# A change to a kernel

A Trainium2 kernel in Tile. Each change is traced through the code before it is run; then its result is given, and at the end why.

## The inputs

From the reference program:

~~~python
D_MODEL = 1024
BATCH = 1
SEQ = 512
DEPTH = 2
MLA_HEADS = 4
QK_NOPE_DIM = 128
QK_ROPE_DIM = 64
QK_HEAD_DIM = QK_NOPE_DIM + QK_ROPE_DIM
V_HEAD_DIM = 128
Q_LORA_RANK = 256
KV_LORA_RANK = 128
ROPE_THETA = 10000.0
SB_HEADS = 4
SB_HEAD_DIM = 128
D_FF = 2816
CONV_WIDTH = 3
BLOCK_Q = 128
SUB = 16
N_SUB = BLOCK_Q // SUB
EPS = 1e-6
N_MOD = 6
MLA_WIDTH = MLA_HEADS * V_HEAD_DIM
SB_WIDTH = SB_HEADS * SB_HEAD_DIM
IN_SPLITS = (Q_LORA_RANK, KV_LORA_RANK, QK_ROPE_DIM, SB_WIDTH, SB_WIDTH, SB_WIDTH, D_MODEL, D_MODEL)
D_IN = sum(IN_SPLITS)
IN_SPLIT_POINTS = [sum(IN_SPLITS[:i + 1]) for i in range(len(IN_SPLITS) - 1)]
kernel_name = "hybrid_mla_stickbreak_convffn_adaln"
_drawn_inputs = setup_inputs
def setup_inputs(seed: int = 0) -> dict:
    key = jax.random.key(seed)
    ks = jax.random.split(key, 24)
    f32 = jnp.float32
    def nrm(k, shape, scale):
        return jax.random.normal(k, shape, f32) * scale
    def gain(k, n):
        return 1.0 + 0.02 * jax.random.normal(k, (DEPTH, n), f32)
    return {
        "x": nrm(ks[0], (BATCH, SEQ, D_MODEL), 1.0),
        "c": nrm(ks[1], (BATCH, D_MODEL), 1.0),
        "positions": jnp.broadcast_to(jnp.arange(SEQ, dtype=jnp.int32)[None, :], (BATCH, SEQ)),
        "w_ada": nrm(ks[2], (DEPTH, D_MODEL, N_MOD * D_MODEL), 0.5 * D_MODEL ** -0.5),
        "b_ada": nrm(ks[3], (DEPTH, N_MOD * D_MODEL), 0.02),
        "g_norm1": gain(ks[4], D_MODEL),
        "w_in": nrm(ks[5], (DEPTH, D_MODEL, D_IN), D_MODEL ** -0.5),
        "b_in": nrm(ks[6], (DEPTH, D_IN), 0.02),
        "g_q_lat": gain(ks[7], Q_LORA_RANK),
        "w_uq": nrm(ks[8], (DEPTH, Q_LORA_RANK, MLA_HEADS * QK_HEAD_DIM), Q_LORA_RANK ** -0.5),
        "g_kv_lat": gain(ks[9], KV_LORA_RANK),
        "w_ukv": nrm(ks[10], (DEPTH, KV_LORA_RANK, MLA_HEADS * (QK_NOPE_DIM + V_HEAD_DIM)), KV_LORA_RANK ** -0.5),
        "g_q_head": gain(ks[11], QK_HEAD_DIM),
        "g_k_head": gain(ks[12], QK_HEAD_DIM),
        "w_branch_mla": nrm(ks[13], (DEPTH, MLA_WIDTH, D_MODEL), MLA_WIDTH ** -0.5),
        "w_branch_sb": nrm(ks[14], (DEPTH, SB_WIDTH, D_MODEL), SB_WIDTH ** -0.5),
        "w_out": nrm(ks[15], (DEPTH, D_MODEL, D_MODEL), D_MODEL ** -0.5),
        "g_norm2": gain(ks[16], D_MODEL),
        "w_up": nrm(ks[17], (DEPTH, D_MODEL, 2 * D_FF), D_MODEL ** -0.5),
        "w_conv": nrm(ks[18], (DEPTH, CONV_WIDTH, 2 * D_FF), CONV_WIDTH ** -0.5),
        "b_conv": nrm(ks[19], (DEPTH, 2 * D_FF), 0.02),
        "w_down": nrm(ks[20], (DEPTH, D_FF, D_MODEL), D_FF ** -0.5),
    }
def setup_inputs(seed=0):
    import zlib
    import numpy as np
    out = dict(_drawn_inputs(seed))
    spreads = {}
    factors = {'g_norm1': 8.0,
     'b_in': 7.96,
     'g_q_lat': 8.0,
     'g_kv_lat': 8.0,
     'g_q_head': 8.0,
     'g_k_head': 8.0,
     'g_norm2': 6.948,
     'b_conv': 7.325}
    for name, (base, spread) in spreads.items():
        noise = np.random.default_rng([zlib.crc32(name.encode()), seed]).standard_normal(out[name].shape)
        drawn = base * np.exp(spread * noise) if base else spread * noise
        out[name] = __import__('jax').numpy.asarray(drawn.astype(out[name].dtype))
    for name, factor in factors.items():
        out[name] = (out[name] * factor).astype(out[name].dtype)
    return out
~~~

## The kernel

This version passes the check below. Parts that the changes do not touch are left out, as marked.

~~~python
import heapq
import numpy as np
import concourse.bass as bass
import concourse.tile as tile
from concourse import mybir
from concourse._compat import with_exitstack
F32 = mybir.dt.float32
F32R = mybir.dt.float32r
I32 = mybir.dt.int32
AF = mybir.ActivationFunctionType
ALU = mybir.AluOpType
P = 128
S = 512
D = 1024
KC = D // P
DEPTH = 2
NH = 4
ROPE = 64
QK = 192
EPS = 1e-6
DFF = 2816
NF = DFF // P
FH = NF // 2
NEG = -1.0e30
SBS = 128.0 ** -0.5
MAGIC = 12582912.0
C_BADA, C_G1, C_G2 = 0, 48, 56
C_BLAT, C_BQ, C_BK, C_BGM, C_BGS = 64, 68, 72, 76, 84
C_GLAT, C_GQ, C_GK = 92, 95, 97
C_BV = 99
C_WC, C_BC = 103, 103 + 3 * 2 * NF
NCOL = C_BC + 2 * NF
UNITS = 237
NAMES = ("xT", "wstream", "wada", "cols", "cvec", "pos", "freqs")
class View:
    def __init__(self, t, p, c, dt, wide=0):
        self.t, self.p, self.c, self.dt, self.wide = t, p, c, dt, wide
    def __getitem__(self, k):
        if not isinstance(k, tuple):
            k = (k, slice(None))
        r = []
        for s, (a, b) in zip(k, (self.p, self.c)):
            lo, hi, _ = s.indices(b - a)
            r.append((a + lo, a + hi))
        return View(self.t, r[0], r[1], self.dt)
    def as_(self, dt):
        return View(self.t, self.p, self.c, dt)
    def f32(self):
        return self.as_(F32)
    def spread(self, n):
        return View(self.t, self.p, self.c, self.dt, n)
    @property
    def n(self):
        return self.c[1] - self.c[0]
    def real(self):
        ap = self.t.mem[self.p[0]:self.p[1], self.c[0]:self.c[1]]
        if self.dt != self.t.dt:
            ap = ap.bitcast(self.dt)
        if self.wide:
            ap = ap.to_broadcast([self.p[1] - self.p[0], self.wide])
        return ap
class Slot:
    def __init__(self, tag, dt, n):
        self.tag, self.dt, self.n = tag, dt, n
        self.mem = None
        self.log = []
        self.users = []
        self.index = -1
class Op:
    __slots__ = ("eng", "name", "kw", "cost", "prio", "need", "succ", "table", "start", "slots", "end", "left", "seq", "alt", "taken")
class Program:
    AFTER = {"pe": 200.0, "act": 145.0, "dve": 130.0, "pool": 160.0, "dma": 2000.0, "adma": 2600.0}
    def __init__(self, tags):
        self.tags = tags
        self.ops = []
        self.bias = 0
    def slot(self, tag, n=S, dt=F32):
        t = Slot(tag, dt, n)
        self.tags[tag]["queue"].append(t)
        return View(t, (0, P), (0, n), dt)
    def add(self, eng, name, cost, table=None, writes=(), reads=(), alt=None, **kw):
        o = Op()
        o.alt, o.taken = alt, False
# ... lines 84 to 86 left out
        o.succ, o.slots, o.need = [], [], set()
        for v, w in [(v, False) for v in reads] + [(v, True) for v in writes]:
            t = v.t
            whole = self.tags[t.tag]["psum"]
            for q, qw, qp, qc in t.log:
                if not (w or qw) and (not whole or q.eng == eng):
                    continue
                if whole or (qp[0] < v.p[1] and v.p[0] < qp[1] and qc[0] < v.c[1] and v.c[0] < qc[1]):
                    if q is not o:
# ... lines 96 to 106 left out
    def order(self):
# ... lines 108 to 126 left out
        def push(time, o):
            nonlocal seq
            seq += 1
            when = time + (1150.0 if o.eng in ("dma", "adma") else 0.0)
            if o.eng in ("act", "dve", "pool"):
                engines[o.eng]["soon"][o] = when
            heapq.heappush(events, (when, seq, "ready", o))
        wanting = []
        def wants(o):
            return o.left == 1 and any(self.tags[t.tag]["psum"] and t.users[0] is o and t.mem is None and t.index < 0 for t in o.slots)
        def release(o, time):
            o.left -= 1
            if o.left == 0:
                push(time, o)
            elif wants(o):
                heapq.heappush(wanting, (o.prio, o.seq, o))
                banks(time)
        def banks(time):
            tg = self.tags["ps"]
            while wanting and tg["used"] < tg["bufs"]:
                o = heapq.heappop(wanting)[2]
                t = next(t for t in o.slots if self.tags[t.tag]["psum"])
                tg["used"] += 1
                t.index = tg["free"].pop(0)
                release(o, time)
        def grant(tg, time):
# ... lines 153 to 155 left out
            while tg["next"] < len(tg["queue"]) and tg["used"] < tg["bufs"]:
                t = tg["queue"][tg["next"]]
                tg["next"] += 1
                if not t.users:
                    continue
                tg["used"] += 1
                t.index = tg["free"].pop(0)
                for o in waiting.get(t, []):
                    release(o, time)
        win = {"n": 0, "busy": 0.0, "over": 0.0, "slow": True}
        def clock(time):
            n = int(time // self.WINDOW)
            while win["n"] < n:
                share = win["busy"] / self.WINDOW
                win["slow"] = share < (0.75 if win["slow"] else 0.39)
                win["n"] += 1
                win["busy"], win["over"] = win["over"], 0.0
            return 2.0 if win["slow"] else 1.0
        def spend(a, b):
            edge = (win["n"] + 1) * self.WINDOW
            win["busy"] += min(b, edge) - a
            win["over"] += max(0.0, b - edge)
# ... lines 178 to 185 left out
        while events:
# ... lines 187 to 192 left out
            elif kind == "end":
# ... lines 194 to 200 left out
                for q in o.succ:
# ... lines 202 to 205 left out
                    elif wants(q):
                        heapq.heappush(wanting, (q.prio, q.seq, q))
                        banks(time)
            for name, e in engines.items():
                while e["free"] <= time:
                    while e["ready"] and e["ready"][0][2].taken:
# ... lines 212 to 221 left out
                    if o is None:
# ... lines 223 to 225 left out
                        cost = o.cost
                    if any(q.prio < o.prio - self.MARGIN and t - time < self.HOLD * cost for q, t in e["soon"].items()):
                        if not other:
                            heapq.heappush(e["ready"], (o.prio, o.seq, o))
                        break
                    if other:
                        heapq.heappop(e["spare"])
                        o.eng, o.name, o.cost, o.kw = o.alt
                    o.taken = True
                    cost = o.cost
                    if name == "pe":
# ... lines 237 to 253 left out
    LEAD = 600
    NEAR = 30
    YIELD = 250.0
    MARGIN = 15
    HOLD = 0.3
    WINDOW = 4096 / 1.2
    def pick(self, e):
        r = e["ready"]
        first = r[0][2]
        if not first.table or first.table == e["table"] or e["table"] is None:
            return heapq.heappop(r)[2]
        best = None
        for it in r:
            o = it[2]
            lead = self.LEAD if o.table else self.NEAR
            if not o.taken and o.table in (None, e["table"]) and o.prio - first.prio < lead and (best is None or it < best):
                best = it
        if best is None:
            return heapq.heappop(r)[2]
        r.remove(best)
        heapq.heapify(r)
        return best[2]
TABLES = {"le": "natural_log_exp_and_others", "sg": "sigmoid_and_others", "si": "silu_and_others"}
TABLE_OF = {AF.Exp: "le", AF.Ln: "le", AF.Sigmoid: "sg", AF.Silu: "si", AF.Sin: "si"}
LAST = 3
FIRST = 4
EARLY = 4
AHEAD = 1
FILLS = 5
EVERY = 4
GATES = 8
BIAS_E = 100
BIAS_R = 250
BIAS_T = 60
BIAS_W = 80
BIAS_S = 60
BIAS_A = 40
BIAS_F = 400
TICKS = {"gm": 1, "bm": 2, "gs": 1, "bs": 2, "up": 1, "down": 1}
class Unit:
    def __init__(self, hi, lo):
        self.parts = hi, lo
    def block(self, n, b, wide=1):
        v = self.parts[n][b // 4]
        return v[:, b % 4 * P:(b % 4 + wide) * P]
@with_exitstack
def trunk_kernel(ctx, tc, keys, xT, wstream, wada, cols, cvec, pos, freqs, out):
    nc = tc.nc
    sizes = {"s": 90, "raw": 3, "sm": 32, "ps": 8, "const": 64}
    tags = {k: {"bufs": v, "psum": k == "ps", "queue": []} for k, v in sizes.items()}
    R = Program(tags)
    def slot(n=S, dt=F32, tag="s"):
        return R.slot(tag, n, dt)
    def bank():
        return R.slot("ps")
    def small(n, dt=F32):
        return R.slot("sm", n, dt)
    def is_psum(v):
        return tags[v.t.tag]["psum"]
    def act(o, i, func, scale=None, bias=None, accum=None, alone=False):
        kw = dict(out=o, in_=i, func=func)
        reads, writes = [i], [o]
        cost = (51 if is_psum(i) else 93) + 0.834 * o.n + 5
        if scale is not None:
            kw["scale"] = scale
            if isinstance(scale, View):
                reads.append(scale)
                cost += 93
        if bias is not None:
            kw["bias"] = bias
            if isinstance(bias, View):
                reads.append(bias)
                cost += 93
        if accum is not None:
            kw["accum_out"] = accum
            cost += 50
            writes.append(accum)
        alt = None
        if accum is None and not alone and func in (AF.Copy, AF.Identity):
            akw = dict(out=o, in0=i, scalar1=1.0 if scale is None else scale, scalar2=bias, op0=ALU.mult)
            if bias is not None:
                akw["op1"] = ALU.add
            alt = ("dve", "tensor_scalar", 66 + (1.041 if is_psum(i) or is_psum(o) else 0.52) * o.n
                   + 60 * (len(reads) - 1), akw)
        R.add("act", "activation", cost, TABLE_OF.get(func), writes, reads, alt, **kw)
    def tt(o, a, b, op, eng="dve"):
        cost = 69 + 1.041 * o.n if eng == "dve" else 147 + 2.1 * o.n
        R.add(eng, "tensor_tensor", cost + 4, None, [o], [a, b], out=o, in0=a, in1=b, op=op)
    def ts(o, a, s1, op0, s2=None, op1=None, eng="dve"):
        reads = [a] + [s for s in (s1, s2) if isinstance(s, View)]
        cost = 62 + (1.041 if is_psum(a) else 0.52) * o.n + 60 * (len(reads) - 1)
        if eng == "pool":
            cost = 160 + 1.02 * o.n
        kw = dict(out=o, in0=a, scalar1=s1, scalar2=s2, op0=op0)
        if op1 is not None:
            kw["op1"] = op1
        R.add(eng, "tensor_scalar", cost + 4, None, [o], reads, **kw)
    def stt(o, a, s, b, op0, op1):
        reads = [a, b] + ([s] if isinstance(s, View) else [])
        R.add("dve", "scalar_tensor_tensor", 129 + 1.041 * o.n + 4, None, [o], reads, out=o, in0=a, scalar=s, in1=b,
              op0=op0, op1=op1)
    def mm(o, w, r, start, stop, skip=False):
        n = o.n
        cost = max(n / 2.4, 106.7) + 10.3 if r.dt == F32R else 2 * max(2 * n / 2.4 + 4.6, 111.0)
        kw = dict(out=o, lhsT=w, rhs=r, start=start, stop=stop)
        if skip:
            kw["skip_group_check"] = True
        R.add("pe", "matmul", cost + 3, None, [o], [w, r], **kw)
    def dma(o, i, nbytes, writes=(), reads=(), eng="dma"):
        R.add(eng, "dma_start", max(nbytes / 360.0 + 10, 480.0) if eng == "dma" else 420.0, None, writes, reads, out=o, in_=i)
    def load(v, src, eng="dma"):
        dma(v, src, (v.p[1] - v.p[0]) * v.n * 4, writes=[v], eng=eng)
    def const(n, dt=F32):
        return R.slot("const", n, dt)
    def memset(v, x):
        R.add("pool", "memset", 142.0, None, [v], [], ap=v, constant=x)
    def select(o, i, cmp, fill, step, chan):
        R.add("pool", "affine_select", 244.0, None, [o], [i], out=o, in_=i, compare_op=cmp, fill=fill, base=0,
              pattern=[[step, P]], channel_multiplier=chan)
    def rounded(src):
        r = const(P, F32R)
        ts(r, src, 1.0, ALU.mult)
        return r
    masks = {}
    cosr, sinr = const(S), const(S)
    colt = [const(NCOL) for _ in range(DEPTH)]
    posv, freq = slot(dt=I32)[:, :P], slot()[:, 0:1]
    load(posv, pos, "adma")
    load(freq, freqs, "adma")
    row = R.slot("raw", D)[0:1]
    load(row, cvec, "adma")
    act(row, row, AF.Silu)
    load(colt[0], cols[0], "adma")
    xs = [slot() for _ in range(KC)]
    for k in range(KC):
        load(xs[k], xT[k])
    cact = const(D)
    ones = const(P)
    memset(ones, 1.0)
    epsc = const(4)
    memset(epsc[:, 0:1], EPS)
    memset(epsc[:, 1:2], QK * EPS)
    memset(epsc[:, 2:3], float(np.pi / 2))
    ident = const(P)
    select(ident, ones, ALU.is_equal, 0.0, -1, 1)
    masks["ident"] = rounded(ident)
    mods = [const(64) for _ in range(DEPTH)]
    for n in range(2):
        ps = bank()
        c = slice(n * S, n * S + S)
        mm(ps, ones[0:1], row[:, c], True, True)
        R.bias = BIAS_S
        act(cact[:, c], ps, AF.Copy)
        R.bias = 0
    def make_masks():
        zer, scr, negm = (slot()[:, :P] for _ in range(3))
        memset(zer, 0.0)
        memset(negm, -1.0)
        select(scr, zer, ALU.is_ge, NEG, -1, 1)
        masks["causal"] = rounded(scr)
        select(scr, zer, ALU.is_gt, NEG, 1, -1)
        masks["strict"] = rounded(scr)
        masks["neg"] = rounded(negm)
        select(scr, negm, ALU.is_ge, 0.0, -1, 1)
        masks["tri"] = rounded(scr)
    def sums(sq):
        ps = bank()
        n = sq.p[1] - sq.p[0]
        for i in range(sq.n // P):
            mm(ps[:, i:i + 1], sq[:, i * P:i * P + P], ones[0:n, 0:1], True, True)
        return ps[:, 0:sq.n // P]
    def rsqrt_cols(sq, div, eps):
        t = sums(sq)
        n = t.n
        v, r, q = small(n), small(n), small(n)
        act(r, t, AF.Ln, scale=1.0 / div, bias=epsc[:, eps:eps + 1])
        act(r, r, AF.Exp, scale=-0.5)
        ts(v, t, -0.5 / div, ALU.mult, -0.5 * (EPS, QK * EPS)[eps], ALU.add)
        tt(q, r, r, ALU.mult)
        tt(q, q, v, ALU.mult)
        stt(r, q, 1.5, r, ALU.add, ALU.mult)
        return r
    def across(col):
        ps = bank()
        for i in range(col.n):
            mm(ps[:, i * P:(i + 1) * P], col[:, i:i + 1].spread(P), ident, True, True)
        return ps[:, 0:col.n * P]
    def split(src):
        hi, lo = slot(dt=F32R), slot(dt=F32R)
        act(hi, src, AF.Copy)
        tt(lo, src, hi.f32(), ALU.subtract)
        return hi, lo
    def square(acc, k, x, c=slice(0, S)):
        if k == 0:
            act(acc[:, c], x[:, c], AF.Square)
            return
        sq = slot()[:, c]
        act(sq, x[:, c], AF.Square)
        tt(acc[:, c], acc[:, c], sq, ALU.add)
    def norm(acc):
        return across(rsqrt_cols(acc, D, 0))
    def rsqrt_wide(sq, div):
        ps = bank()
        mm(ps, ones, sq, True, True)
        r = slot()
        rsqrt_of(ps, div, r, slot())
        return r
    def rsqrt_of(ps, div, r, q):
        act(r, ps, AF.Ln, scale=1.0 / div, bias=epsc[:, 0:1])
        act(r, r, AF.Exp, scale=-0.5)
        stt(q, ps, div * EPS, r, ALU.add, ALU.mult)
        stt(q, q, -0.5 / div, r, ALU.mult, ALU.mult)
        stt(r, q, 1.5, r, ALU.add, ALU.mult)
    def modulate(l, i, k, x, r, h, c=slice(0, S)):
        s = mods[l][:, 48 + 8 * i + k:49 + 8 * i + k]
        sh = mods[l][:, 24 * i + k:24 * i + k + 1]
        t = slot()[:, c]
        hi, lo = (p[:, c] for p in h)
        stt(t, x[:, c], s, r, ALU.mult, ALU.mult)
        act(hi, t, AF.Identity, bias=sh)
        stt(lo, t, sh, hi.f32(), ALU.add, ALU.subtract)
        return hi, lo
    def pair():
        return slot(dt=F32R), slot(dt=F32R)
    HALF = (slice(0, S // 2), slice(S // 2, S))
    def residual(xs, tiles, prods, gate, acc):
        ps = [[], []]
        def close(i):
            for m, p in zip(tiles, ps[i]):
                x = xs[m][:, HALF[i]]
                stt(x, p, gate[:, m:m + 1], x, ALU.mult, ALU.add)
                square(acc, m, xs[m], HALF[i])
            return norm(acc[:, HALF[i]])
# ... lines 487 to 494 left out
    def grouped(l, i, xs, r, later, blocks, banks, kk=KC):
        h = [pair() for _ in range(kk)]
        for n in range(2):
            c = HALF[n]
# ... lines 499 to 507 left out
    def ada_tile(l, m):
        o = mods[l][:, m:m + 1]
        part = small(1)
        for half in range(2):
            raw = slot()
            load(raw, wada[l, m, half])
            dst = (part, o)[half]
            first = (colt[l][:, C_BADA + m:C_BADA + m + 1], part)[half]
            c = cact[:, half * S:(half + 1) * S]
            R.add("dve", "tensor_tensor_reduce", 134 + 1.041 * S, None, [raw, dst], [raw, c, first], out=raw, in0=raw,
                  in1=c, scale=1.0, scalar=first, op0=ALU.mult, op1=ALU.add, accum_out=dst)
        ada_gain(l, m, o)
    def ada_gain(l, m, o):
        j, k = divmod(m, 8)
        if j in (1, 4):
            i = j // 4
            g = (C_G1, C_G2)[i] + k
            d = 48 + 8 * i + k
            stt(mods[l][:, d:d + 1], o, 1.0, colt[l][:, g:g + 1], ALU.add, ALU.mult)
    def ada_rest():
        for l in range(DEPTH):
            for m in range(16 if l == 0 else 0, 48):
                ada_tile(l, m)
                yield
    bg = [None]
    ticking = [True]
    def tick():
        if bg[0] is not None and next(bg[0], "end") == "end":
            bg[0] = None
    def unit(*key, w=D, eng="dve"):
        u = len(keys)
        keys.append(key)
        raw = slot(D, tag="raw")
        load(raw[:, :w], wstream[u][:, :w])
        hi, lo = [], []
        for a, b in [(a, min(a + S, w)) for a in range(0, w, S)]:
            hi.append(slot(dt=F32R)[:, :b - a])
            lo.append(slot(dt=F32R)[:, :b - a])
            act(hi[-1], raw[:, a:b], AF.Copy)
            tt(lo[-1], raw[:, a:b], hi[-1].f32(), ALU.subtract, eng)
        for _ in range(TICKS.get(key[0], 0) if ticking[0] else 0):
            tick()
        return Unit(hi, lo)
    def mm3(ps, w, b, r, first, last, skip=False):
        mm(ps, w.block(0, b), r[0], first, False, skip)
        mm(ps, w.block(0, b), r[1], False, False, skip)
        mm(ps, w.block(1, b), r[0], False, last, skip)
    def mtile(rhs, *key):
        w = unit(*key)
        ps = bank()
        for k in range(8):
            mm3(ps, w, k, rhs[k], k == 0, k == 7)
        return ps
    def rope_tables():
# ... lines 562 to 568 left out
        for stage in (2.0 ** 12, 1.0):
            ts(k, a, float(1.0 / (two_pi * stage)), ALU.mult, MAGIC, ALU.add)
            ts(k, k, -MAGIC, ALU.add)
            for c in (c1, c2, c3):
                stt(a, k, -c * stage, a, ALU.mult, ALU.add)
        pif = float(np.nextafter(np.float32(np.pi), np.float32(0)))
        ts(a, a, pif, ALU.min, -pif, ALU.max)
        act(k, a, AF.Abs)
        act(k, k, AF.Sin, scale=-1.0, bias=epsc[:, 2:3])
        act(a, a, AF.Sin)
        R.bias = BIAS_R
        for q in range(4):
            for o, t, f in ((cosr, k, 1.0), (sinr, a, -1.0 if q % 2 else 1.0)):
                for i in range(4):
                    act(o[32 * q:32 * q + 32, i * P:i * P + P], t[32 * i:32 * i + 32], AF.Copy, scale=f)
    def rotate(x, gain):
        t, u, v = slot(), slot(), slot()
        stt(u, x, gain, sinr, ALU.mult, ALU.mult)
        stt(t, x, gain, cosr, ALU.mult, ALU.mult)
        for a in range(0, P, 32):
            b = a ^ 32
            act(v[a:a + 32], u[b:b + 32], AF.Copy)
        tt(t, t, v, ALU.add)
        return t
    def latents(l, us):
        cl = colt[l]
        lat = []
        for grp, div in (((0, 1), 256), ((2,), 128)):
# ... lines 597 to 603 left out
            for m in grp:
                t = slot()
                stt(t, us[m], cl[:, C_GLAT + m:C_GLAT + m + 1], r, ALU.mult, ALU.mult)
                lat.append(split(t))
        t = slot()
        act(t[0:64], us[3][0:64], AF.Square)
        rsq = t[0:64]
        t = rotate(us[3], cl[:, C_GK + 1:C_GK + 2])
        hi, low = slot(dt=F32R), pair()
        act(hi, t, AF.Copy)
        for i in range(2):
            a, b = slice(64 * i, 64 * i + 64), slice(64 - 64 * i, 128 - 64 * i)
            tt(low[i][a], t[a], hi[a].f32(), ALU.subtract)
            ts(low[i][b], hi[b].f32(), 0.0, ALU.mult)
        return lat, rsq, (hi, low)
    def packed():
        a = [slot(dt=F32R) for _ in range(5)]
        v = {}
        for n in range(2):
            v[0, n] = a[n]
            v[1, n] = a[2 + n][:, 0:384]
            v[3, n] = a[2 + n][:, 384:512]
            v[2, n] = a[4][:, 256 * n:256 * n + 256]
        groups = [(a[0], a[1]), (a[2], a[3]), (a[4][:, 0:256], a[4][:, 256:512])]
        return v, groups
    def flip(o, i):
        R.add("pe", "transpose", 60.0, None, [o], [i, ident], out=o, in_=i, identity=ident)
    def mla_proj(l, hd, lat, rsq, heads):
        cl = colt[l]
        even = hd % 2 == 0
        w = unit("head", l, hd, w=896 if even else 384)
        gq, gqr = cl[:, C_GQ:C_GQ + 1], cl[:, C_GQ + 1:C_GQ + 2]
        gk = cl[:, C_GK:C_GK + 1]
        pk = bank()
        mm3(pk, w, 4 if even else 2, lat[2], True, True)
        sqk = slot()
        act(sqk, pk, AF.Square)
        kh = slot(dt=F32R), slot(dt=F32R)
        act(kh[0], pk, AF.Copy, scale=gk)
        stt(kh[1], pk, gk, kh[0].f32(), ALU.mult, ALU.subtract)
        pq = bank()
        for k in range(2):
# ... lines 646 to 648 left out
        if even:
# ... lines 650 to 654 left out
            t = rotate(pr, gqr)
            both = pair()
            for i in range(2):
                a, b = slice(64 * i, 64 * i + 64), slice(64 - 64 * i, 128 - 64 * i)
                act(both[i][a], t[a], AF.Copy)
                tt(both[i][b], t[a], both[i][a].f32(), ALU.subtract)
            heads["r"] = both, sqr
        both, sqr = heads["r"]
        a = slice(64 * (hd % 2), 64 * (hd % 2) + 64)
        sqn = slot()
        act(sqn, pq, AF.Square)
        tt(sqn[a], sqn[a], sqr[a], ALU.add)
        qh = slot(dt=F32R), slot(dt=F32R)
        act(qh[0], pq, AF.Copy, scale=gq)
        stt(qh[1], pq, gq, qh[0].f32(), ALU.mult, ALU.subtract)
        yield
        rqs = rsqrt_cols(sqn, 1.0, 1)
        if even:
            vals = []
            for g in range(2):
                pv = bank()
                for i in range(2):
                    b = slice((2 * g + i) * P, (2 * g + i) * P + P)
                    o = pv[:, 256 * i:256 * i + 256]
                    mm(o, lat[2][0][:, b], w.block(0, 5, 2), True, False)
                    mm(o, lat[2][0][:, b], w.block(1, 5, 2), False, False)
                    mm(o, lat[2][1][:, b], w.block(0, 5, 2), False, True)
                vals.append(split(pv))
            heads["v"] = vals
        vals = heads["v"]
        vv = [[vals[j // 2][n][:, 256 * (j % 2) + P * (hd % 2):][:, :P] for j in range(4)] for n in range(2)]
        heads[hd] = qh, both[hd % 2], kh, vv, rqs, rks
        yield
    def mla_attend(hd, heads, krh, ys):
        qh, rh, kh, vv, rqs, rks = heads.pop(hd)
        p3, p20, p1 = slot(), slot(), slot()
        pv_ = {3: p3, 2: p20[:, 0:384], 0: p20[:, 384:512], 1: p1[:, 0:256]}
        for i in range(4):
            b = slice(i * P, i * P + P)
            L = (i + 1) * P
            sc = bank()
            o = sc[:, :L]
            n = 0
            for qa, ka in ((qh[0], kh[0]), (qh[0], kh[1]), (qh[1], kh[0]), (rh, krh[0]), (rh, krh[1][hd % 2])):
                mm(o, qa[:, b], ka[:, :L], n == 0, n == 4)
                if n == 0:
                    mm(sc[:, i * P:L], masks["ident"], masks["causal"], False, False)
                n += 1
            sm = small(4)
            p = pv_[i]
            R.add("dve", "tensor_tensor_reduce", 75 + 1.041 * L, None, [p, sm[:, 0:1]], [o, rks[:, :L]], out=p, in0=o,
                  in1=rks[:, :L], scale=1.0, scalar=-3.0e38, op0=ALU.mult, op1=ALU.max, accum_out=sm[:, 0:1])
            ts(sm[:, 1:2], sm[:, 0:1], rqs[:, i:i + 1], ALU.mult, -1.0, ALU.mult)
            act(p, p, AF.Exp, scale=rqs[:, i:i + 1], bias=sm[:, 1:2], accum=sm[:, 2:3])
            R.add("dve", "reciprocal", 78.0, None, [sm[:, 3:4]], [sm[:, 2:3]], out=sm[:, 3:4], in_=sm[:, 2:3])
            ts(p, p, sm[:, 3:4], ALU.mult)
            yield
        pt, groups = packed()
        for n, js in enumerate(((0,), (1, 3), (2,))):
            tr = bank()
            c0 = 0
            for j in js:
                for i in range(j, 4):
                    flip(tr[:, c0:c0 + P], pv_[i][:, j * P:(j + 1) * P])
                    c0 += P
            hi, lo = groups[n]
            act(hi, tr[:, :c0], AF.Copy)
            tt(lo, tr[:, :c0], hi.f32(), ALU.subtract)
            yield
        py = bank()
        for j in range(4):
            b = slice(j * P, j * P + P)
            o = py[:, j * P:]
            mm(o, vv[0][j], pt[j, 0], j == 0, False)
            mm(o, vv[0][j], pt[j, 1], False, False)
            mm(o, vv[1][j], pt[j, 0], False, j == 3)
        ys[hd] = slot()
        act(ys[hd], py, AF.Copy)
        yield
    def sb_evac(l, hd, n, ps, bqs, res):
        f = slot()
        if n == 0:
            act(f, ps, AF.Identity, scale=SBS, bias=bqs[:, hd:hd + 1])
        else:
            c = (C_BK if n == 1 else C_BV) + hd
            act(f, ps, AF.Identity, bias=colt[l][:, c:c + 1])
        if n == 2:
            ps = bank()
            for i in range(4):
                flip(ps[:, i * P:i * P + P], f[:, i * P:i * P + P])
            f = ps
        res[hd, n] = split(f)
    def sb_proj(l, hd, n, h, bqs, res):
        sb_evac(l, hd, n, mtile(h, "qkv"[n], l, hd), bqs, res)
    def sb_head(hd, res, ys):
        q, k, v = (res.pop((hd, n)) for n in range(3))
        bk = [bank() for _ in range(3)]
        zv = {0: bk[0], 1: bk[1][:, 0:384], 3: bk[1][:, 384:512], 2: bk[2][:, 0:256]}
        parts = [bk[0], bk[1], bk[2][:, 0:256]]
        for J in (1, 3, 2, 0):
            z = zv[J]
            b = slice(J * P, J * P + P)
            sk = J == 3
            mm(z, k[0][:, b], q[0][:, J * P:], not sk, False, sk)
            mm(z[:, :P], masks["ident"], masks["strict"], False, False, sk)
            mm(z, k[0][:, b], q[1][:, J * P:], False, False, sk)
            mm(z, k[1][:, b], q[0][:, J * P:], False, True, sk)
        yield
        sp, groups = packed()
        fs = {}
        for n in (1, 2, 0):
            z = parts[n]
            f = slot()[:, :z.n]
            act(f, z, AF.Abs)
            act(f, f, AF.Exp, scale=-1.0)
            act(f, f, AF.Ln, bias=1.0)
            hi, lo = groups[n]
            stt(f, z, 0.0, f, ALU.max, ALU.add)
            act(hi, f, AF.Copy)
            tt(lo, f, hi.f32(), ALU.subtract)
            fs[n] = f
            yield
        later = {2: (sp[3, 0], sp[3, 1])}
        both = slot(dt=F32R)
        for J, f, g, part in ((1, fs[2], fs[1][:, 384:512], (both[:, 0:256], both[:, 256:512])),
                              (0, fs[1][:, 0:384], fs[2], tuple(a[:, 0:384] for a in pair()))):
            tt(f[:, P:], f[:, P:], g, ALU.add)
            hi, lo = later[J] = part
            act(hi, f, AF.Copy)
            tt(lo, f, hi.f32(), ALU.subtract)
        yield
        aa, agroups = packed()
        for n, js in ((2, (2,)), (1, (1, 3)), (0, (0,))):
            for J in js:
                z = zv[J]
                for part in later.get(J, ()):
                    mm(z[:, P:], masks["neg"], part, False, False, True)
                mm(z, masks["tri"], sp[J, 0], False, False, True)
                mm(z, masks["tri"], sp[J, 1], False, True, True)
            z = parts[n]
            hi, lo = agroups[n]
            f = slot()[:, :z.n]
            act(f, z, AF.Exp)
            act(hi, f, AF.Copy)
            tt(lo, f, hi.f32(), ALU.subtract)
            yield
        py = bank()
        for J in range(4):
            b = slice(J * P, J * P + P)
            o = py[:, J * P:]
            mm(o, v[0][:, b], aa[J, 0], J == 0, False)
            mm(o, v[0][:, b], aa[J, 1], False, False)
            mm(o, v[1][:, b], aa[J, 0], False, J == 3)
        ys[NH + hd] = slot()
        act(ys[NH + hd], py, AF.Copy)
        yield
    def gate(l, m, n, h):
        ps = mtile(h, ("gm", "gs")[n], l, m)
        c = (C_BGM, C_BGS)[n] + m
        g = slot()
        act(g, ps, AF.Identity, bias=colt[l][:, c:c + 1])
        return g
    def branch(n, ys, w, half):
        ps = bank()
        for k in range(4):
            mm3(ps, w, 4 * half + k, ys[NH * n + k], k == 0, k == 3)
        return ps
    def weave(a, b, fill):
        n = 0
        while a or b:
            for g in (a, b):
                if g and next(g, "end") == "end":
                    if g is a:
                        a = None
                    else:
                        b = None
            n += 1
            if n % EVERY == 0:
                fill()
    def layer(l, xs, xsrc, first, r=None, later=None):
        cl = colt[l]
        nb = 7 if l else 8
        if l == 0:
            R.bias = BIAS_T
            rope_tables()
            R.bias = 0
            tot = [bank()[:, c] for c in HALF]
            acc = slot()
            for k in range(KC - 1):
                square(acc, k, xs[k])
            for c in HALF:
                square(acc, KC - 1, xs[-1], c)
            for n, c in enumerate(HALF):
                mm(tot[n], ones, acc[:, c], True, True)
            r = slot()
            for n, c in enumerate(HALF):
                rsqrt_of(tot[n], D, r[:, c], slot()[:, c])
            R.bias = BIAS_A
            ada_tile(0, 8)
            ada_tile(0, 0)
            R.bias = BIAS_W
            w = unit("first", l, 0, w=P * nb)
            R.bias = 0
            banks = [bank() for _ in range(nb)]
            h = [pair()]
            for n, c in enumerate(HALF):
                p = modulate(l, 0, 0, xs[0], r[:, c], h[0], c)
                for g in range(nb):
                    mm3(banks[g][:, c], w, g, p, n == 0, False, True)
            for k in range(1, KC):
                R.bias = BIAS_A
                ada_tile(0, 8 + k)
                ada_tile(0, k)
                w = unit("first", l, k, w=P * nb)
                R.bias = 0
                h.append(modulate(l, 0, k, xs[k], r, pair()))
                for g in range(nb):
                    mm3(banks[g], w, g, h[k], False, k == KC - 1, True)
        else:
            banks = [bank() for _ in range(nb)]
            ws = [unit("first", l, k, w=P * nb) for k in range(EARLY)]
            h, rb = grouped(l, 0, xs, r, later, lambda g, k: (ws[k], g), banks, EARLY)
            for k in range(EARLY, KC):
                w = unit("first", l, k, w=P * nb)
                p = pair()
                for r_, c in zip((r, rb), HALF):
                    modulate(l, 0, k, xs[k], r_, p, c)
                h.append(p)
                for g in range(nb):
                    if k < KC - 1:
                        mm3(banks[g], w, g, p, False, False, True)
                    else:
                        for n, c in enumerate(HALF):
                            mm3(banks[g][:, c], w, g, [a[:, c] for a in p], False, True, n == 1)
        first()
        bqs = small(4)
        ts(bqs, cl[:, C_BQ:C_BQ + 4], SBS, ALU.mult)
        res, ys, heads, gates = {}, {}, {}, {}
        fills = [("sb", hd, n) for hd in range(NH) for n in range(3)][nb - 4:]
        fills += [("gate", m + i, n) for m in range(0, KC, 2) for n in range(2) for i in range(2)][:GATES]
        def fill(bias=0):
            if not fills:
                return
            kind, a, n = fills.pop(0)
            R.bias = bias
            ticking[0] = False
            if kind == "sb":
                sb_proj(l, a, n, h, bqs, res)
            else:
                gates[n, a] = gate(l, a, n, h)
            R.bias = 0
            ticking[0] = True
        us = []
        for m in range(4):
            u = slot()
            act(u, banks[m], AF.Identity, bias=cl[:, C_BLAT + m:C_BLAT + m + 1])
            us.append(u)
        R.bias = BIAS_E
        for n in range(nb - 4):
            sb_evac(l, n // 3, n % 3, banks[4 + n], bqs, res)
        R.bias = 0
        for _ in range(FILLS):
            fill(BIAS_F)
        lat, rsq, krh = latents(l, us)
        def latent():
            yield from mla_proj(l, 0, lat, rsq, heads)
            for hd in range(NH):
                if hd + 1 < NH:
                    yield from mla_proj(l, hd + 1, lat, rsq, heads)
                yield from mla_attend(hd, heads, krh, ys)
        def stick():
            for hd in range(NH):
                while any((hd, n) not in res for n in range(3)):
                    fill()
                yield from sb_head(hd, res, ys)
        weave(latent(), stick(), fill)
        def half_gates(m):
            for n in range(2):
                for i in (m, m + 1):
                    if (n, i) not in gates:
                        gates[n, i] = gate(l, i, n, h)
        while fills:
            fill()
        half_gates(0)
        ys = {n: split(y) for n, y in sorted(ys.items())}
        mg = []
        for m in range(0, KC, 2):
            if m:
                half_gates(m)
            for n in range(2):
                for i in (m, m + 1):
                    act(gates[n, i], gates[n, i], AF.Sigmoid)
            for n in range(2):
                w = unit(("bm", "bs")[n], l, m)
                for half in range(2):
                    g = gates[n, m + half]
                    tt(g, g, branch(n, ys, w, half), ALU.mult)
            for i in (m, m + 1):
                tt(gates[0, i], gates[0, i], gates[1, i], ALU.add)
                mg.append(split(gates[0, i]))
        xs = []
        acc = slot()
        for m in range(KC):
            t = slot()
            load(t, xsrc[m]) if xsrc is not keep else dma(t, keepv[m], 262144, writes=[t], reads=[kv[m]])
            xs.append(t)
            if m < KC - LAST:
                ps = mtile(mg, "out", l, m)
                stt(t, ps, mods[l][:, 16 + m:17 + m], t, ALU.mult, ALU.add)
                square(acc, m, t)
        ws = {m: unit("out", l, m) for m in range(KC - LAST, KC)}
        def prods(m, p, c):
            for k in range(KC):
                mm3(p, ws[m], k, [a[:, c] for a in mg[k]], k == 0, k == KC - 1)
        r, later = residual(xs, range(KC - LAST, KC), prods, mods[l][:, 16:24], acc)
        order = [(f, n) for f in range(FH) for n in range(2)]
        chan = lambda f, n: n * NF + f
        ups = [unit("up", l, chan(f, n)) for f, n in order[:FIRST]]
        banks = [bank() for _ in range(FIRST)]
        h, _ = grouped(l, 1, xs, r, later, lambda g, k: (ups[g], k), banks)
        acc = slot()
        for half in range(2):
            ff = []
            for f in range(FH):
                c = []
                for n in range(2):
                    ch = chan(half * FH + f, n)
                    ps = banks.pop(0) if banks else mtile(h, "up", l, ch)
                    t = slot()
                    wc = [cl[:, C_WC + 2 * NF * i + ch:C_WC + 2 * NF * i + ch + 1] for i in range(3)]
                    act(t, ps, AF.Identity, scale=wc[2], bias=cl[:, C_BC + ch:C_BC + ch + 1])
                    for i in (1, 0):
                        d = 2 - i
                        stt(t[:, d:], ps[:, :S - d], wc[i], t[:, d:], ALU.mult, ALU.add)
                    c.append(t)
                act(c[0], c[0], AF.Silu)
                t = slot()
                tt(t, c[0], c[1], ALU.mult)
                ff.append(split(t))
            ws = {}
            def prods(m, p, c):
                for k in range(FH):
                    b = m * FH + k
                    if b // 8 not in ws:
                        ws[b // 8] = unit("down", l, half * FH + b // 8)
                    mm3(p, ws[b // 8], b % 8, [a[:, c] for a in ff[k]], k == 0, k == FH - 1)
            whole = KC - LAST if half and l + 1 < DEPTH else KC
            for m in range(whole):
                ps = bank()
                prods(m, ps, slice(0, S))
                stt(xs[m], ps, mods[l][:, 40 + m:41 + m], xs[m], ALU.mult, ALU.add)
                if half and l + 1 < DEPTH:
                    square(acc, m, xs[m])
# ... lines 1008 to 1012 left out
    dp = ctx.enter_context(tc.tile_pool(name="dp", bufs=1, space=bass.MemoryType.DRAM))
    keep = dp.tile([KC, P, S], F32, name="keep")
    keepv = keep
    def first():
        make_masks()
        for l in range(1, DEPTH):
            load(colt[l], cols[l])
        bg[0] = ada_rest()
    r = later = None
    for l in range(DEPTH):
        if l:
            after = later
            def later(after=after, xs=xs):
                r = after()
                for k in range(KC):
                    dma(keepv[k], xs[k], 262144, reads=[xs[k]], writes=[kv[k]])
                return r
        xs, r, later = layer(l, xs, keep if l else xT, first if l == 0 else (lambda: None), r, later)
    for k in range(KC):
        dma(out[k], xs[k], 262144, reads=[xs[k]])
    order = R.order()
    if Program.report:
        print("predicted", R.length)
    pools = {}
    for k, tg in tags.items():
        space = {"space": bass.MemoryType.PSUM} if tg["psum"] else {}
        pools[k] = ctx.enter_context(tc.tile_pool(name=f"p_{k}", bufs=1, **space))
    width = {k: max([t.n for t in tg["queue"]] or [1]) for k, tg in tags.items()}
    engines = {"pe": nc.tensor, "act": nc.scalar, "dve": nc.vector, "pool": nc.gpsimd, "dma": nc.sync, "adma": nc.scalar}
    count = 0
    table = next(o.table for o in R.ops if o.table)
    nc.scalar.preload_act_table_set(TABLES[table])
    with tc.manual_schedule():
        for o in order:
            for t in o.slots:
                if t.mem is None:
                    count += 1
                    if t.tag == "const":
                        t.mem = pools["const"].tile([P, t.n], t.dt, name=f"c{count}", tag=f"c{count}")
                    else:
                        name = f"{t.tag}_{t.index}"
                        t.mem = pools[t.tag].tile([P, width[t.tag]], t.dt, name=name, tag=name)
            if o.table and o.table != table:
                table = o.table
                nc.scalar.preload_act_table_set(TABLES[table])
            kw = {k: v.real() if isinstance(v, View) else v for k, v in o.kw.items()}
            if o.name == "memset":
                engines[o.eng].memset(kw["ap"], kw["constant"])
# ... lines 1061 to 1091 left out
def _columns(l, i):
    col = lambda v: np.reshape(v, (-1, P)).T
    b = i["b_in"][l]
    both = lambda v: np.concatenate([v, v])
    parts = [col(i["b_ada"][l]), col(i["g_norm1"][l]), col(i["g_norm2"][l]),
             col(b[0:384]), col(both(b[384:448])), col(b[448:960]), col(b[960:1472]),
             col(b[1984:3008]), col(b[3008:4032]),
             col(i["g_q_lat"][l]), col(i["g_kv_lat"][l]),
             col(i["g_q_head"][l][:128]), col(both(i["g_q_head"][l][128:])),
             col(i["g_k_head"][l][:128]), col(both(i["g_k_head"][l][128:])),
             col(b[1472:1984]), col(i["w_conv"][l][0]), col(i["w_conv"][l][1]), col(i["w_conv"][l][2]), col(i["b_conv"][l])]
    return np.concatenate(parts, axis=1)
def kernel(**inputs):
# ... lines 1105 to 1107 left out
    from concourse.bass_utils import run_bass_kernel_spmd as _run
    i = {k: np.asarray(v) for k, v in inputs.items()}
    half = np.arange(32, dtype=np.float32) * np.float32(2.0 / ROPE)
    inv_freq = np.float32(1.0) / (10000.0 ** half.astype(np.float64)).astype(np.float32)
    host = {
# ... lines 1113 to 1115 left out
        "freqs": np.tile(inv_freq, 4)[:, None],
        "cvec": i["c"].reshape(1, D),
        "pos": np.repeat(i["positions"].reshape(4, 1, P), 32, axis=1).reshape(P, P),
    }
    shapes = {k: (v.shape, v.dtype) for k, v in host.items()}
    shapes["wstream"] = ((UNITS, P, D), np.dtype("float32"))
    nc = _bacc.Bacc("TRN2", target_bir_lowering=False, num_devices=1)
    args = []
    for name in NAMES:
        shape, dtype = shapes[name]
        args.append(nc.dram_tensor(f"in_{name}_dram", shape, _mybir.dt.from_np(dtype), kind="ExternalInput").ap())
    dt = _mybir.dt.from_np(np.dtype("float32"))
    args.append(nc.dram_tensor("out_0_dram", (KC, P, S), dt, kind="ExternalOutput").ap())
# ... lines 1129 to 1142 left out
~~~

## The check

Each version is built for the chip and then run in the instruction-level simulator with its race detector on. The run must end, and the outputs must be finite and agree with the reference within bounds. A version can fail by a data race, a semaphore race, a deadlock, NaN or inf, wrong values, a read of memory that it has not written, or a refusal by the build. The simulator fills memory that was never written with NaN and refuses most reads of bytes that still belong to an earlier tile. Tile gives a tile its slot at its first write; tiles of one tag take their slots in the order in which the code first writes them, while other ready work may be reordered; a deadlock over slots is found when the kernel is built. The race detector takes semaphore waits and drains, with what follows from them, as order. Queue order serves between TensorE's matmuls and transposes, except in the row-tile case below; on another engine it does not order a compute instruction's write after an earlier compute instruction's read, whatever the distance. It also counts as data races, when nothing orders them, two engines on one PSUM bank and 32-partition quadrant, reads included; two matmuls from different row tiles of one tiling mode into one bank and quadrant; and two Pool instructions in which different Q7 cores both read or both write the same 16 partitions, the cores being counted from each operand's start partition. A wait on an engine's compute instruction covers its earlier compute instructions. Most reads of SBUF or PSUM bytes last written under another tensor's name are refused, padding included.

## Change 1, to the kernel above

~~~diff
--- before.py
+++ after.py
@@ -411,8 +411,6 @@
         memset(negm, -1.0)
         select(scr, zer, ALU.is_ge, NEG, -1, 1)
         masks["causal"] = rounded(scr)
-        select(scr, zer, ALU.is_gt, NEG, 1, -1)
-        masks["strict"] = rounded(scr)
         masks["neg"] = rounded(negm)
         select(scr, negm, ALU.is_ge, 0.0, -1, 1)
         masks["tri"] = rounded(scr)
@@ -742,10 +740,16 @@
             ps = bank()
             for i in range(4):
                 flip(ps[:, i * P:i * P + P], f[:, i * P:i * P + P])
-            f = ps
-        res[hd, n] = split(f)
+            last = slot()[:, 0:P]
+            act(last, ps[:, 3 * P:], AF.Copy)
+            res[hd, n] = split(ps) + (last,)
+        else:
+            res[hd, n] = split(f) + (f,)
     def sb_proj(l, hd, n, h, bqs, res):
         sb_evac(l, hd, n, mtile(h, "qkv"[n], l, hd), bqs, res)
+    def strict(n, f):
+        for a in (0, 3 * P)[:2 if n == 1 else 1]:
+            select(f[:, a:a + P], f[:, a:a + P], ALU.is_gt, 0.0, 1, -1)
     def sb_head(hd, res, ys):
         q, k, v = (res.pop((hd, n)) for n in range(3))
         bk = [bank() for _ in range(3)]
@@ -755,8 +759,10 @@
             z = zv[J]
             b = slice(J * P, J * P + P)
             sk = J == 3
+            if sk:
+                mm(z, k[2][:, b], q[2][:, J * P:], False, True, sk)
+                continue
             mm(z, k[0][:, b], q[0][:, J * P:], not sk, False, sk)
-            mm(z[:, :P], masks["ident"], masks["strict"], False, False, sk)
             mm(z, k[0][:, b], q[1][:, J * P:], False, False, sk)
             mm(z, k[1][:, b], q[0][:, J * P:], False, True, sk)
         yield
@@ -770,6 +776,7 @@
             act(f, f, AF.Ln, bias=1.0)
             hi, lo = groups[n]
             stt(f, z, 0.0, f, ALU.max, ALU.add)
+            strict(n, f)
             act(hi, f, AF.Copy)
             tt(lo, f, hi.f32(), ALU.subtract)
             fs[n] = f
@@ -795,6 +802,9 @@
             hi, lo = agroups[n]
             f = slot()[:, :z.n]
             act(f, z, AF.Exp)
+            strict(n, f)
+            if n == 1:
+                last = f[:, 384:512]
             act(hi, f, AF.Copy)
             tt(lo, f, hi.f32(), ALU.subtract)
             yield
@@ -802,9 +812,12 @@
         for J in range(4):
             b = slice(J * P, J * P + P)
             o = py[:, J * P:]
+            if J == 3:
+                mm(o, v[2], last, False, True)
+                continue
             mm(o, v[0][:, b], aa[J, 0], J == 0, False)
             mm(o, v[0][:, b], aa[J, 1], False, False)
-            mm(o, v[1][:, b], aa[J, 0], False, J == 3)
+            mm(o, v[1][:, b], aa[J, 0], False, False)
         ys[NH + hd] = slot()
         act(ys[NH + hd], py, AF.Copy)
         yield
~~~

### Trace

1. The diff, hunk by hunk.
- Hunk 1, `make_masks`: drops the `is_gt` select into `scr` and the const tile `masks["strict"]`.
- Hunk 2, `sb_evac`: for n == 2 adds an "s" slot `last`, copied from `ps[:, 384:512]`; for q and k the tuple keeps the fp32 slot `f`. It also adds `strict(n, f)`, an in-place Pool `affine_select` on 128 columns.
- Hunk 3, scores: J == 3 becomes one fp32 matmul into `bk[1][:, 384:512]`; the `ident` × `strict` matmul goes.
- Hunk 4: `strict(n, f)` after the softplus.
- Hunk 5: `strict(n, f)` after `Exp`; `last = f[:, 384:512]` for n == 1.
- Hunk 6, bank `py`: J == 3 becomes one fp32 matmul with `stop`; J 0 to 2 carry no `stop`.

2. Hunk 1. Does any reader of `masks["strict"]` remain? Its only use was the matmul removed in hunk 3. `scr` is still written for "causal", read by `rounded`, then rewritten for "tri". `Program.add` logs that write against the earlier read, so the order is drawn as for any other overlap. Lines 84 to 86 and 96 to 106 of `add` are left out.

3. Which entries does `strict` keep? The arguments `ALU.is_gt, ..., 1, -1` are those of the removed mask: value = column − partition, kept where it is above 0. In `z` the partition is the key, from `k[..][:, b]` as `lhsT`, and the column is the query from `J * P`. So key < query is kept and the rest becomes 0.0. Diagonal blocks by part:
- n = 0 (J = 0, 512 columns): block at 0:128, `a = 0`.
- n = 1 (J = 1 at 0:384, J = 3 at 384:512): blocks at 0 and 384, `(0, 3 * P)[:2]`.
- n = 2 (J = 2, 256 columns): block at 0:128, `a = 0`.
All four diagonal blocks are covered and every slice lies inside `f[:, :z.n]`.

4. First use, after `stt(f, z, 0.0, f, ALU.max, ALU.add)`. Earlier, a masked z of −1e30 gave softplus max(z, 0) + ln(1 + 0) = 0. Now the select writes 0.0 at the same entries. `sp`, `fs` and `later` read `f` after the select, so the sums fed through `masks["tri"]` and `masks["neg"]` are unchanged.

5. Second use, after `act(f, z, AF.Exp)`. The banks `bk` are accumulated onto: `mm(z, masks["tri"], sp[J, 0], False, False, True)` adds to the scores. Earlier a masked entry held about −1e30 and `Exp` gave 0. Now it holds the raw score plus the tri sum. The mask "tri" is −1 where partition ≥ column, so the entry (key s, query t) receives −Σ sp[k, t] over k ≥ s. For a masked entry s ≥ t, every k ≥ s is also masked, so the sum is 0. The `later` terms go to `z[:, P:]` only. `Exp` therefore sees the bare score z on the masked half. For kept entries the argument is z − softplus(z) − (more), which is ≤ 0.

6. How large is the bare score?
- `g_norm1` is scaled by 8, so its gain is about 8.
- `ada_gain` forms (scale + 1) × g. The scale is silu(c) · `w_ada`: E[silu²] is about 0.36, the weight deviation is 0.5/32, so the deviation is 0.6 × 32 × 0.5/32 = 0.3.
- h has a deviation near 8 × √1.09 ≈ 8.35; the shift adds about 0.3.
- `w_in` has deviation 1/32 over 1024 terms, so q and k have deviation about 8.35. `b_in` at 0.16 is small.
- The SB q and k are not normalised in `sb_evac`; q is only multiplied by `SBS`.
- z = SBS × Σ over 128 terms: deviation 8.35² × √128 × 128^−0.5 ≈ 70.

7. Does `Exp` overflow? fp32 exp passes its largest value at z ≈ 88.7, which is 1.27 deviations, about 10% of entries. One diagonal block has 128 × 129 / 2 = 8256 masked entries, so roughly 800 exceed the limit. The first block met is layer 0, head 0, `n = 2`, J = 2. The Trainium skill page "ScalarE: Activation LUTs" says exp overflows for far positive input and that out-of-range inputs may be clamped in the profile stage. In fp32 arithmetic `f` holds +inf there, as the output of this `act`.

8. What becomes of those values? `strict(n, f)` then reads `f[:, a:a + P]` on Pool and replaces the masked entries with 0.0. A select does not multiply, so `hi`, `lo` and `last` would be finite afterwards. The inf lives in SBUF between two instructions: written by the `Exp`, read by the `affine_select`. The check lists NaN or inf as a way to fail, and an inf on the way counts. The Trainium skill does not say how the simulator treats an intermediate inf that is later overwritten. The passing version never formed one here, since its argument was −1e30 or ≤ 0.

9. Hunk 3, PSUM bits. The order is J = 1, 3, 2, 0. J = 1 writes `bk[1][:, 0:384]` with `start`, M = 128, which clears the bits of the whole bank on all four quadrants, as the Trainium skill page "PSUM — Partial Sum Buffer" states. J = 3 without `start` finds columns 384:512 clear and overwrites, then sets them, so the tri matmuls add. `k[2]` and `q[2]` are the fp32 `f`, written by `act(f, ps, AF.Identity, ...)` before `split`. Both operands are fp32 in SBUF, shapes 128 × 128.

10. Hunk 6. J = 0 starts `py` over 512 columns. J = 1, 2 add on 128: and 256:. J = 3 adds `v[2]ᵀ · last` on 384:512 with `stop`. `v[2]` is the transposed block 3, keys on partitions, written by `act(last, ps[:, 3 * P:], AF.Copy)`. `last` is bound at n == 1, before this loop, and `f` is not rewritten after its select. Earlier too, only the final matmul on 384: carried `stop`.

11. Hunk 2, the bank `ps`. It is now read by ACT (`last`, `hi`) and DVE (`lo`). `add` treats PSUM tags as `whole` and draws an edge between reads on different engines. Tile serialises two engines on one bank.

12. Pool legality. The operands of `select` are SBUF, partitions 0 to 127, input and output the same view, so each Q7 core stays on its own 16 partitions. The two selects of n = 1 touch disjoint columns.

13. Slots. Each head holds three more "s" slots (q `f`, k `f`, `last`) until `sb_head` uses them. With FILLS = 5 about three heads can be pending, some nine slots of the 90. `grant` and `order` are partly left out, so the peak cannot be formed. A shortage in the kernel's own scheduler is possible but not shown. Pool sizes are unchanged and one const tile goes.

14. Weighing. Masks, PSUM flags, shapes and engine rules close in steps 2 to 4 and 9 to 12. The slot pressure of step 13 is only possible. The overflow of steps 5 to 7 is certain on every schedule, at the first second-phase `act(f, z, AF.Exp)` of layer 0. A pass needs the transient inf to be tolerated until `strict` clears it. The forecast is a failure by inf on the way.

Verdict before the run: it produces NaN or inf (chance of passing: 27 in 100).

### Result

The version produced NaN or inf.

~~~text
NonfiniteError: dt.float32@ps_0_775_set:[[512, 128], [1, 256]]_acted has 863 nonfinite elements, 2.6336669921875%
~~~

## Trying a fix

Steps 5 to 7 found this. The message's 256 columns on 128 partitions fit `n = 2`, `J = 2`, at `act(f, z, AF.Exp)`; 863 of 32768 is the printed 2.63%, beside step 7's roughly 800. The argument needs an upper bound before `Exp`.

~~~diff
--- before.py
+++ after.py
@@ -802,5 +802,6 @@
             hi, lo = agroups[n]
             f = slot()[:, :z.n]
-            act(f, z, AF.Exp)
+            ts(f, z, 0.0, ALU.min)
+            act(f, f, AF.Exp)
             strict(n, f)
             if n == 1:
~~~

Kept arguments are at most 0 apart from rounding, so the minimum preserves them; masked ones now give at most 1 before `strict` clears them. The `ts` reuses `f`, taking no slot or bank, and `add` draws its edges. It adds six DVE instructions per layer pair of heads, which shifts the order slightly. A slot shortage or a wrong value in the later `py` matmuls, hidden until now, remains possible but unlikely. Chance of passing: 88 in 100.

The patched version passed the check.

The run confirms that a bound of 0 before `Exp` removes the overflow and that nothing behind it fails the check; the patched version was not run on a chip. The patch cures the fault and keeps the whole change. It gives up the direct `Exp` from the bank, adding one DVE pass per part over all columns, though only the diagonal blocks need it. The softplus `Exp` has `scale=-1.0` after `Abs`, so it needs no mending.

## Why change 1 failed

The deciding rule follows from the message and the code: in this check an activation result must be finite when produced, whatever overwrites it later. Before the change the matmul of `masks["ident"]` with `masks["strict"]` had put about −1e30 into the bank, so the same `Exp` gave 0 on masked entries.

By the code, the select replaces every masked entry with 0.0 before `hi`, `lo` or `last` read `f`, so likely only the checker objects; a chip was not run.

The trace in hindsight. The forecast was right. Step 7 decided it, on steps 5 and 6, and named the part that failed. The result settles the doubt of step 8: the simulator stops at the inf without letting the select clear it. It also settles step 13 as far as the build: no slot shortage stopped it. The pass of the patched version bears out the masking of steps 3 and 4 and the matmuls of steps 9 and 10, taken together. Steps 2 and 11 rest partly on left-out lines of `add`, step 13 on `grant` and `order`. Step 11 also passes over the alternative that `act` gives a `Copy`: `last` or `hi` may move to DVE in `order`, after `add` has compared the engines, and the order between those two reads of the bank then rests on Tile. The sizes in step 6 are estimates from the input scales, which the count supports.

To carry over. When an additive mask before an `Exp` is replaced by a select after it, work out the largest unmasked argument from the input scales and compare it with the fp32 overflow point near 88.7.
